# A change to a kernel

A Trainium2 kernel in Tile for eight cores. Each change is traced through the code before it is run; then its result is given, and at the end why.

## The inputs

From the reference program:

~~~python
D_MODEL = 1024
BATCH = 1
SEQ = 1024
DEPTH = 1
D_HEAD = 64
H_SB = 8
H_DSA = 8
H_IDX = 8
D_IDX = 32
SB_W = H_SB * D_HEAD
DSA_W = H_DSA * D_HEAD
IDX_QW = H_IDX * D_IDX
IN_COLS = 3 * SB_W + 3 * DSA_W + IDX_QW + D_IDX + H_IDX + 2 * D_MODEL
D_FF = 4 * D_MODEL
N_META = 16
BLOCK_Q = 128
K_SEL_MAX = 256
ROPE_THETA = 500000.0
RMS_EPS = 1e-6
kernel_name = "hybrid_stickbreak_dsa_gated"
_drawn_inputs = setup_float32
def setup_float32(seed: int = 0) -> dict:
    key = jax.random.key(0)
    ks = jax.random.split(key, 16)
    nrm = lambda k, shape, scale: jax.random.normal(k, shape, jnp.float32) * scale
    return {
        "x": nrm(ks[0], (BATCH, SEQ, D_MODEL), 1.0),
        "meta_tokens": nrm(ks[1], (N_META, D_MODEL), 1.0),
        "w_in": nrm(ks[2], (DEPTH, D_MODEL, IN_COLS), D_MODEL ** -0.5),
        "b_gate": nrm(ks[3], (DEPTH, 2 * D_MODEL), 0.1),
        "w_branch_sb": nrm(ks[4], (DEPTH, SB_W, D_MODEL), SB_W ** -0.5),
        "w_branch_dsa": nrm(ks[5], (DEPTH, DSA_W, D_MODEL), DSA_W ** -0.5),
        "w_out": nrm(ks[6], (DEPTH, D_MODEL, D_MODEL), D_MODEL ** -0.5),
        "g_mix_pre": 1.0 + nrm(ks[7], (DEPTH, D_MODEL), 0.02),
        "g_mix_post": 1.0 + nrm(ks[8], (DEPTH, D_MODEL), 0.02),
        "w_mlp_in": nrm(ks[9], (DEPTH, D_MODEL, D_FF), D_MODEL ** -0.5),
        "w_mlp_out": nrm(ks[10], (DEPTH, D_FF, D_MODEL), D_FF ** -0.5),
        "g_mlp_pre": 1.0 + nrm(ks[11], (DEPTH, D_MODEL), 0.02),
        "g_mlp_post": 1.0 + nrm(ks[12], (DEPTH, D_MODEL), 0.02),
    }
def setup_float32(seed=0):
    import zlib
    import numpy as np
    out = dict(_drawn_inputs(seed))
    spreads = {}
    factors = {'g_mix_post': 30.502, 'g_mlp_pre': 38.498, 'g_mlp_post': 63.238}
    for name, (base, spread) in spreads.items():
        noise = np.random.default_rng([zlib.crc32(name.encode()), seed]).standard_normal(out[name].shape)
        drawn = base * np.exp(spread * noise) if base else spread * noise
        out[name] = __import__('jax').numpy.asarray(drawn.astype(out[name].dtype))
    for name, factor in factors.items():
        out[name] = (out[name] * factor).astype(out[name].dtype)
    return out
def setup_inputs():
    return {k: jnp.asarray(v).astype(jnp.bfloat16) for k, v in setup_float32(0).items()}
~~~

## The kernel

This version passes the check below. Parts that the changes do not touch are left out, as marked.

~~~python
import contextlib
import numpy as np
import ml_dtypes
import concourse.bass as bass
import concourse.tile as tile
from concourse import mybir
from concourse.libnrt import PhysicalAddress, get_dma_mask_from_physical, logical_to_physical_core_id
BF = mybir.dt.bfloat16
F32 = mybir.dt.float32
AF = mybir.ActivationFunctionType
OP = mybir.AluOpType
AX = mybir.AxisListType
GROUPS = [list(range(8))]
T = 1040
NB = 9
NEG = -1e30
NIT = 13
def input_shard_spec():
    return {"x": (None, ("core_a", "core_b", "hbm"), None)}
def _tables():
    inv16 = 500000.0 ** (-np.arange(8) * (2.0 / 16))
    inv8 = 500000.0 ** (-np.arange(4) * (2.0 / 8))
# ... lines 23 to 25 left out
    def put(dst, pos, inv, at):
        h = len(inv)
        a = pos[:, None] * inv[None, :]
        dst[: len(pos), at:at + h] = np.cos(a)
        dst[: len(pos), at + h:at + 2 * h] = -np.sin(a)
        dst[: len(pos), at + 2 * h:at + 3 * h] = np.sin(a)
# ... lines 32 to 42 left out
    kt[0] = np.tile(np.cos(ang), (2, 1))
# ... lines 44 to 47 left out
def kernel(tc, ins, outs):
    nc = tc.nc
    V, S, P, G, SY = nc.vector, nc.scalar, nc.tensor, nc.gpsimd, nc.sync
    out = outs[0]
    tb = {k: nc.inline_tensor(v, name="tbl_" + k) for k, v in _tables().items()}
    es = contextlib.ExitStack()
    with es:
        sb = es.enter_context(tc.sbuf_pool(name="sb", bufs=1))
        wk = es.enter_context(tc.sbuf_pool(name="wk", bufs=2))
        e1cm = tc.sbuf_pool(name="e1", bufs=1)
        e1 = e1cm.__enter__()
        p1 = es.enter_context(tc.psum_pool(name="p1", bufs=2))
        p2cm = tc.psum_pool(name="p2", bufs=2)
        p2 = p2cm.__enter__()
        p3cm = tc.psum_pool(name="p3", bufs=1)
        p3 = p3cm.__enter__()
        def bank(shape=(128, 512), dt=F32):
            return p1.tile(list(shape), dt, name="bank")
        def big(shape=(128, 2, 512), dt=F32):
            return p2.tile(list(shape), dt, name="big")
        def acc2():
            return p3.tile([128, 2, 512], F32, name="acc2")
        def flat(pz):
            return pz[:].rearrange("p a b -> p (a b)")
        win = ins["w_in"][0]
        x = ins["x"][0]
        def wcols(a, n):
            return win[:, a:a + n].rearrange("(k p) c -> p k c", p=128)
        xo = sb.tile([128, 1024], BF, name="xo")
        SY.dma_start(xo[:], x)
        gbc = e1.tile([128, 1024], BF, name="gbc")
        SY.dma_start(gbc[:], ins["g_mix_pre"][0:1, :].broadcast_to([128, 1024]))
        bc = sb.tile([128, 384], BF, name="bc")
        SY.dma_start(bc[:], tb["bc"][:, :])
        ident, ntri, cmask = bc[:, 0:128], bc[:, 128:256], bc[:, 256:384]
        xm = e1.tile([16, 1024], BF, name="xm")
        wix = e1.tile([128, 8, 296], BF, name="wix")
# ... lines 85 to 87 left out
        ft = sb.tile([128, 80], F32, name="ft")
        SY.dma_start(ft[:], tb["ft"][bass.ds(pid, 1)].rearrange("o p s -> (o p) s"))
        cb = e1.tile([128, T], BF, name="cb")
        SY.dma_start(cb[:], tb["cb"][bass.ds(pid, 1)].rearrange("o p s -> (o p) s"))
        wh = e1.tile([128, 8, 336], BF, name="wh")
        def wdyn(seg):
            return win[:, bass.ds(pid * 64 + seg * 512, 64)].rearrange("(k p) c -> p k c", p=128)
        def whload(j):
            SY.dma_start(wh[:, :, 64 * j:64 * j + 64], wdyn((4, 2, 5, 0, 1)[j]))
        whload(0)
        whload(1)
        def ring(f, src):
            return sb.tile([128, 4096], BF, name="wst", bufs=5)
        def hold(ap, dep):
            G.tensor_copy(ap[0:1, 0:1], dep)
        def rcols(a, dep=None):
            t = ring(None, None)
            if dep is not None:
                hold(t, dep)
            t = t[:].rearrange("p (k c) -> p k c", c=512)
            SY.dma_start(t, wcols(a, 512))
            return t
        def rrows(wname, r0, pool=None):
            if pool is None:
                t = ring(None, None)
            else:
                t = pool.tile([128, 4096], BF, name="wsu", bufs=5)
            t = t[:].rearrange("p (k c) -> p k c", c=1024)
            SY.dma_start(t, ins[wname][0][r0:r0 + 512, :].rearrange("(k p) c -> p k c", p=128))
            return t
        mhalf = sb.tile([128, 1], F32, name="mhalf")
        G.memset(mhalf[:], -0.5)
        ones = sb.tile([128, 128], BF, name="ones")
        G.memset(ones[:], -1.0)
        qz = e1.tile([128, 8, 128], BF, name="qz")
        G.memset(qz[:], 0.0)
        vds = sb.tile([128, NB, 65], BF, name="vds")
        kall = sb.tile([128, 8, T], BF, name="kall")
        qdT = sb.tile([128, 8, 128], BF, name="qdT")
        junk = sb.tile([128, T], BF, name="junk")
        ENG = {mybir.EngineType.PE, mybir.EngineType.Activation, mybir.EngineType.DVE}
        hTo = sb.tile([128, 8, 128], BF, name="hTo")
        hTx = e1.tile([128, 8, 128], BF, name="hTx")
        hTm = e1.tile([128, 8, 16], BF, name="hTm")
        kro = e1.tile([128, 4, 32], BF, name="kro")
        kxo = e1.tile([128, 128], BF, name="kxo")
        qk = e1.tile([128, 8, 32], BF, name="qk")
        wixv = e1.tile([128, 8], F32, name="wixv")
        krm = e1.tile([16, 4, 32], BF, name="krm")
        kxm = e1.tile([128, 16], BF, name="kxm")
        rt = e1.tile([128, 8, 16], F32, name="rt")
        ssq = wk.tile([128, 2], F32, name="ssq")
        ssm = wk.tile([16, 2], F32, name="ssm")
        r = wk.tile([128, 1], F32, name="rsr", bufs=4)
        rm = wk.tile([128, 1], F32, name="rsr", bufs=4)
        xg0 = wk.tile([128, 1024], BF, name="xg0", tag="xn", bufs=3)
        h = wk.tile([128, 1024], BF, name="h", tag="xn", bufs=3)
        hm2 = wk.tile([128, 1024], BF, name="hm2", tag="xn", bufs=3)
        def rope(dst, ps, np_, heads, hd, half, at, rs=None):
            t1 = wk.tile([128, 9, 2, 8], F32, name="rp1")
            t2 = wk.tile([128, 9, 2, 8], F32, name="rp2")
# ... lines 149 to 151 left out
            def tab(o):
                return ft[:np_, at + o * half:at + (o + 1) * half].unsqueeze(1).broadcast_to([np_, heads, half])
            def mul(o, i0, t):
                if rs is None:
                    V.tensor_tensor(o, i0, t, OP.mult)
                else:
                    V.scalar_tensor_tensor(o, i0, rs, t, OP.mult, OP.mult)
# ... lines 159 to 166 left out
        def trh(src, j, np_=128):
            ps = bank([128, 4, 128], BF)
            for k in range(4):
                P.transpose(ps[:, k, :np_], src[:np_, 512 * j + 128 * k:512 * j + 128 * k + 128], ident[:np_, :np_])
            return ps
        pix = big()[:, 0, :]
        def pixm(k0, k1):
            for k in range(k0, k1):
                P.matmul(pix[:, 0:256], hTx[:, k, :], wix[:, k, 0:256], start=(k == 0), stop=False, skip_group_check=True)
                P.matmul(pix[:, 256:264], hTx[:, k, :], wix[:, k, 288:296], start=False, stop=(k == 7), skip_group_check=True)
        warm = e1.tile([128, 512], BF, name="warm", tag="qsT")
# ... lines 178 to 223 left out
        kxa = e1.tile([128, 8, 128], BF, name="kxa")
# ... lines 225 to 227 left out
        hT = [e1.tile([128, 8, 4, 128], BF, name=f"hT{j}") for j in range(2)]
# ... lines 229 to 236 left out
        wkk = e1.tile([128, 8, 80], BF, name="wkk")
# ... lines 238 to 241 left out
        d64 = wk.tile([128, 1], BF, name="d64")
# ... lines 243 to 249 left out
        kt = e1.tile([80, T], F32, name="kt")
# ... lines 251 to 255 left out
        bg = sb.tile([4, 512], BF, name="bg")
# ... lines 257 to 259 left out
        for nm in ("g_mix_post", "g_mlp_pre", "g_mlp_post"):
            t = sb.tile([128, 1024], BF, name="b" + nm)
# ... lines 262 to 269 left out
        CH = [(0, 16, 0), (16, 512, 0), (528, 512, 1)]
        def hmov(k, c):
            c0, w, j = c
            if w == 16:
                return hTm[:, k, :]
            return hT[k // 4][:, 4 * j:4 * j + 4, k % 4, :]
        G.tensor_copy(wkk[:, :, 0:64], wh[:, :, 0:64])
        G.tensor_copy(wkk[:, :, 64:80], wh[:, :, 320:336])
        kT = sb.tile([64, T], BF, name="kT")
        vT = e1.tile([128, T], BF, name="vT")
        acc = sb.tile([128, T], F32, name="acc")
        pzs, rls = {}, {}
        def sc(h):
            pzs[h] = acc2() if h % 3 == 2 else big()
            for j in range(2):
                P.matmul(pzs[h][:, j, :], qz[:, h, :], kxa[:, 4 * j:4 * j + 4, :], start=True,
                         stop=True)
        def rlu(h):
            rls[h] = wk.tile([128, 1024], F32, name="rl")
            S.activation(rls[h][:], flat(pzs[h]), AF.Relu)
        def ac(h):
            V.scalar_tensor_tensor(acc[:, 16:T], rls[h][:], wixv[:, h:h + 1], cb[:, 16:T] if h == 0 else acc[:, 16:T],
                                   OP.mult, OP.add)
        kps = {}
        def kmm(i, k0, k1):
            c0, w, _ = CH[i]
            if k0 == 0:
                kps[i] = bank()
            for k in range(k0, k1):
                P.matmul(kps[i][:80, :w], wkk[:, k, :], hmov(k, CH[i]), start=(k == 0), stop=(k == 7))
        def kev(i):
            c0, w, _ = CH[i]
            ps = kps[i]
            ra = wk.tile([80, 512], F32, name="ra")
            rb = wk.tile([16, 512], F32, name="rb")
            S.copy(ra[:, :w], ps[:80, :w])
            S.copy(kT[:, c0:c0 + w], ps[0:64, :w])
            G.tensor_tensor(rb[:, :w], ra[64:80, :w], kt[64:80, c0:c0 + w], OP.mult)
            G.tensor_tensor(ra[0:16, :w], ra[0:16, :w], kt[0:16, c0:c0 + w], OP.mult)
            G.tensor_tensor(kT[0:16, c0:c0 + w], ra[0:16, :w], rb[:, :w], OP.add)
        with tc.manual_schedule(engines=ENG):
# ... lines 311 to 326 left out
            for h in range(8):
                P.matmul(pst[:, h, :], qz[:, h, :], kxm[:], start=True, stop=True, skip_group_check=True)
            V.scalar_tensor_tensor(rt[:], pst[:], 0.0, wixv[:].unsqueeze(2).broadcast_to([128, 8, 16]), OP.max, OP.mult)
            V.tensor_reduce(acc[:, 0:16], rt[:].rearrange("p h m -> p m h"), AX.X, OP.add)
            rlu(2)
            ac(1)
# ... lines 333 to 358 left out
        mx = sb.tile([128, 4], F32, name="mx")
        steps = sb.tile([128, NIT + 2], F32, name="steps")
        cnt = sb.tile([128, 1], F32, name="cnt")
        u = sb.tile([128, 1], F32, name="u")
        V.tensor_reduce(mx[:, 0:1], acc[:], AX.X, OP.max)
        V.tensor_tensor_reduce(junk[:], cb[:], acc[:], 1.0, 0.0, OP.subtract, OP.max, mx[:, 1:2])
        V.tensor_tensor(mx[:, 2:3], mx[:, 0:1], mx[:, 1:2], OP.add)
        V.tensor_scalar(mx[:, 2:3], mx[:, 2:3], 1.0001, 1e-20, OP.mult, OP.add)
        V.tensor_scalar(steps[:], pw, mx[:, 2:3], None, OP.mult)
        base = wk.tile([128, 1], F32, name="base")
        V.tensor_tensor(base[:], steps[:, 0:1], mx[:, 1:2], OP.subtract)
        e = wk.tile([128, 1], F32, name="e")
        G.memset(e[:], 0.0)
        ge = junk
        for k in range(NIT):
            V.scalar_tensor_tensor(ge[:], acc[:], e[:], base[:].broadcast_to([128, T]), OP.subtract, OP.is_ge,
                                   accum_out=cnt[:])
            nb = wk.tile([128, 1], F32, name="base")
            V.scalar_tensor_tensor(nb[:], base[:], e[:], steps[:, k + 1:k + 2], OP.add, OP.subtract)
            base = nb
            e = wk.tile([128, 1], F32, name="e")
# ... lines 380 to 384 left out
        g1 = sb.tile([128, T], BF, name="g1")
        gm = sb.tile([128, T], BF, name="gm")
        M = sb.tile([128, T], BF, name="M")
        V.tensor_scalar(g1[:], acc[:], hi, None, OP.is_ge, OP.add, accum_out=cnt[:])
        V.scalar_tensor_tensor(ge[:], acc[:], lo, g1[:], OP.is_ge, OP.subtract)
        V.tensor_scalar(u[:], cnt[:], -1.0, 256.0, OP.mult, OP.add)
        V.tensor_scalar(gm[:], g1[:], -NEG, NEG, OP.mult, OP.add)
        V.tensor_tensor_scan(acc[:], ge[:], ge[:], 0.0, OP.add, OP.bypass)
        V.tensor_scalar(g1[:], ge[:], -NEG, None, OP.mult)
        V.scalar_tensor_tensor(ge[:], acc[:], u[:], g1[:], OP.is_le, OP.mult)
        V.tensor_tensor(M[:], ge[:], gm[:], OP.add)
        for c in CH:
            c0, w, j = c
            ps = bank() if w == 16 else big()[:, 0, :]
            for k in range(8):
                P.matmul(ps[:, :w], wh[:, k, 64:192], hmov(k, c), start=(k == 0), stop=(k == 7))
            S.copy(vT[:, c0:c0 + w], ps[:, :w])
        qr = e1.tile([128, 8, 64], BF, name="qr")
        prs = e1.tile([128, 8, 2, 8], F32, name="prs")
        qt = [e1.tile([128, 8, 2, 8], F32, name=f"qt{j}") for j in range(2)]
        ksT = e1.tile([128, T], BF, name="ksT")
        L8 = e1.tile([128, 1024], BF, name="L8")
        at8 = e1.tile([128, 1024], BF, name="at8")
        G.tensor_copy(ksT[64:65, 0:1], dep)
        G.memset(ksT[64:128], 0.0)
        for t in (L8, at8):
            hold(t, d64[0:1, 0:1])
            G.memset(t[:], 0.0)
        vsb = e1.tile([128, NB, 2, 64], BF, name="vsb")
        G.memset(vsb[:, 8], 0.0)
        for b0 in (0, 4, 8):
            nb = min(4, NB - b0)
            n = 128 if b0 < 8 else 16
            ps = bank([128, 4, 128], BF)
            for j in range(nb):
                b = b0 + j
                s0 = 0 if b == 8 else 16 + 128 * b
                P.transpose(ps[:n, j, :], vT[:, s0:s0 + n], ident)
            S.copy(vsb[:n, b0:b0 + nb], ps[:n, :nb, 0:64].unsqueeze(2).broadcast_to([n, nb, 2, 64]))
            S.copy(vds[:n, b0:b0 + nb, 0:64], ps[:n, :nb, 64:128])
        vall = sb.tile([128, 8, NB * 65], BF, name="vall")
        with tc.collective(replica_groups=GROUPS, shared_outs=[kall[0:64], vall[:]], sems=1, stream="kv") as cc:
            n1 = cc.remote_dma_broadcast_einops(kall[0:64], kT[:], remote_sem=cc.sems[0], repeat="R p f -> S p R f")
            n2 = cc.remote_dma_broadcast_einops(vall[:], vds[:].rearrange("p b c -> p (b c)"), remote_sem=cc.sems[0],
                                                repeat="R p f -> S p R f")
            cc.wait_inc(cc.sems[0], n1 + n2, acquire=[kall[0:64], vall[:]])
        pq = bank()
        for k in range(8):
            P.matmul(pq[:], hTo[:, k, :], wqd[:, k, :], start=(k == 0), stop=(k == 7))
        S.copy(qr[:, :, 16:], pq[:].rearrange("p (h d) -> p h d", d=64)[:, :, 16:])
        S.copy(prs[:], pq[:].rearrange("p (h d) -> p h d", d=64)[:, :, 0:16].rearrange("p h (a d) -> p h a d", a=2))
        for j in range(2):
            G.tensor_tensor(qt[0][:, :, j], prs[:, :, j], ft[:, 12:20].unsqueeze(1).broadcast_to([128, 8, 8]), OP.mult)
# ... lines 438 to 441 left out
        for t in range(4):
            P.transpose(pt[:, t, :], qr[:, 2 * t:2 * t + 2, :].rearrange("p a d -> p (a d)"), ident)
        qv = qdT[0:64].rearrange("p (t e) q -> p e t q", e=2)
        S.mul(qv[:, 0], pt[0:64], 0.125)
        S.mul(qv[:, 1], pt[64:128], 0.125)
        G.tensor_copy(kall[64:65, :, 0:1], qr[64:65, 0, 0:1].unsqueeze(1).broadcast_to([1, 8, 1]))
        for r in range(8):
            G.memset(kall[64:128, r, :], 1.0)
        tg = sb.tile([128, 2048], BF, name="tg")
        gps = {}
        def gmm(j, k0, k1):
            if k0 == 0:
                gps[j] = bank()
            for k in range(k0, min(k1, 8)):
                P.matmul(gps[j][:], hTo[:, k, :], wg[j][:, k, :], start=(k == 0), stop=False)
            if k1 == 9:
                P.matmul(gps[j][:], ident[0:4, j:j + 1].broadcast_to([4, 128]), bg[:], start=False, stop=True)
        def gev(j, bias=None):
            S.activation(tg[:, 512 * j:512 * j + 512], gps[j][:], AF.Tanh, scale=0.5, bias=zb[:] if bias is None else bias)
        gmm(0, 0, 9)
        gev(0, 0.0)
        vmb = sb.tile([128, 2, 4, 65], BF, name="vmb")
        G.memset(vmb[:], 0.0)
        for h in range(8):
            SY.dma_start(vmb[16 * h:16 * h + 16, h // 4, h % 4, :], vall[0:16, h, 65 * 8:65 * 9])
        qsT = e1.tile([128, 1024], BF, name="qsT")
        for c in CH:
            c0, w, j = c
            ps = bank() if w == 16 else big()[:, 0, :]
            for k in range(8):
                P.matmul(ps[:, :w], wh[:, k, 192:320], hmov(k, c), start=(k == 0), stop=(k == 7))
            if w > 16:
                S.copy(qsT[:, c0 - 16:c0 - 16 + w], ps[:, :w])
            S.mul(ksT[0:64, c0:c0 + w], ps[64:128, :w], 0.125)
        def blk(b):
            return (128, 128 * b, 16 + 128 * b) if b < 8 else (128, 0, 0)
        order = list(range(7, -1, -1)) + [8]
        L, Lc = [None] * NB, [None] * NB
        def halves(q0):
            for j in (1, 0):
                s0, s1 = max(q0, 512 * j), 512 * j + 512
                if s0 < s1:
                    yield j, s0, s1
        zlast = [None]
        def zmm(pz, b, last):
            n, q0, k0 = blk(b)
            for j, s0, s1 in halves(q0):
                diag = b < 8 and s0 == q0
                zi = P.matmul(pz[:n, j, s0 - 512 * j:512], ksT[:, k0:k0 + n], qsT[:, s0:s1],
                              start=True, stop=last and not diag, skip_group_check=True)
                zlast[0] = getattr(zi, "ins", zi)
                if diag:
                    P.matmul(pz[:n, j, s0 - 512 * j:s0 - 512 * j + 128], ident, cmask,
                             start=False, stop=last, skip_group_check=True)
        for i, b in enumerate(order):
            n, q0, k0 = blk(b)
            w = 1024 - q0
            pz = big()
            zmm(pz, b, True)
            L[b] = e1.tile([128, w], BF, name=f"L{b}")
            S.activation(L[b][:n], flat(pz)[:n, q0:1024], AF.Softplus)
            if b < 7:
                Lc[b] = e1.tile([128, w - 128], BF, name=f"Lc{b}")
                up = L[7][:] if b == 6 else None
                if b == 6:
                    G.tensor_tensor(Lc[b][:], L[b][:, 128:], L[7][:], OP.add)
                else:
                    G.tensor_tensor(Lc[b][:, 0:128], L[b][:, 128:256], L[b + 1][:, 0:128], OP.add)
                    G.tensor_tensor(Lc[b][:, 128:], L[b][:, 256:], Lc[b + 1][:], OP.add)
            if b == 0:
                break
        n, q0, k0 = blk(8)
        pz = big()
        zmm(pz, 8, True)
        L[8] = L8
        S.activation(L8[:16], flat(pz)[:16], AF.Softplus)
        zb = sb.tile([128, 1], F32, name="zb")
        S.mul(zb[:], L8[:, 0:1], 0.0)
        nmh = sb.tile([128, 8], F32, name="nmh")
        nm2 = sb.tile([128, 8], F32, name="nm2")
        nm0 = sb.tile([128, 3], F32, name="nm0")
        tt = sb.tile([128, 8, 16], F32, name="tt")
        osb = acc2()
        pzs, ats, zms, zh, pes, pts, pTs, st, zt, xt = {}, {}, {}, {}, {}, {}, {}, {}, {}, {}
        pst = None
        def zp(b, mid=None):
            n, q0, k0 = blk(b)
            pz = pzs[b] = big()
            nx = 0 if b == 8 else b + 1
            for j, s0, s1 in halves(q0):
                diag = b < 8 and s0 == q0
                P.matmul(pz[:n, j, s0 - 512 * j:512], ksT[:, k0:k0 + n], qsT[:, s0:s1], start=True, stop=False,
                         skip_group_check=True)
                if diag:
                    P.matmul(pz[:n, j, s0 - 512 * j:s0 - 512 * j + 128], ident, cmask, start=False, stop=False,
                             skip_group_check=True)
                if nx < 8:
                    x0 = 128 * nx
                    if x0 >= s0 and x0 < s1:
                        P.matmul(pz[:n, j, x0 - 512 * j:x0 - 512 * j + 128], ones[:, :n], L[nx][:, 0:128],
                                 start=False, stop=False, skip_group_check=True)
                    y0 = max(x0 + 128, s0)
                    if nx < 7 and y0 < s1:
                        P.matmul(pz[:n, j, y0 - 512 * j:512], ones[:, :n], Lc[nx][:, y0 - x0 - 128:s1 - x0 - 128],
                                 start=False, stop=False, skip_group_check=True)
                P.matmul(pz[:n, j, s0 - 512 * j:512], ntri[:n, :n], L[b][:n, s0 - q0:s1 - q0],
                         start=False, stop=True, skip_group_check=True)
                if mid and j == 1:
                    mid()
        def ex(b):
            n, q0, k0 = blk(b)
            at = ats[b] = at8 if b == 8 else wk.tile([128, 1024], BF, name="at", tag="xn", bufs=3)
            m = 16 if b == 8 else 128
            S.activation(at[:m, 0:1024 - q0], flat(pzs[b])[:m, q0:1024], AF.Exp)
        def ob(b):
            n, q0, k0 = blk(b)
            for j, s0, s1 in halves(q0):
                P.matmul(osb[:, j, s0 - 512 * j:512], vsb[:n, b].rearrange("p a d -> p (a d)"), ats[b][:n, s0 - q0:s1 - q0],
                         start=(b == 7 and j == 1) or (b == 3 and j == 0), stop=(b == 8), skip_group_check=True)
        def zhalf(h, j):
            zh[h, j] = bank()
            P.matmul(zh[h, j][:], qdT[:, h, :], kall[:, h, 16 + 512 * j:528 + 512 * j], start=True, stop=True)
        def zhmax(h, j):
            if j == 0:
                if h < 2:
                    zms[h] = wk.tile([128, 1024], F32, name="rl")
                else:
                    zms[h] = sb.tile([128, T], F32, name="zm2", tag="acc")[:, 0:1024]
            V.tensor_tensor_reduce(zms[h][:, 512 * j:512 * j + 512], zh[h, j][:], M[:, 16 + 512 * j:528 + 512 * j], -1.0,
                                   nm2[:, h:h + 1] if j == 0 else nm0[:, h:h + 1], OP.add, OP.min,
                                   nm0[:, h:h + 1] if j == 0 else nmh[:, h:h + 1])
        def zexp(h):
            if h % 4 < 2:
                pes[h] = sb.tile([128, T], BF, name="pe", tag=("gm", "g1")[h % 4])
            else:
                pes[h] = lt.tile([128, 1024], BF, name="pe", bufs=2)
            S.activation(pes[h][:, 0:1024], zms[h][:, 0:1024], AF.Exp, bias=nmh[:, h:h + 1], scale=-1.0)
        with tc.manual_schedule(engines=ENG):
            gmm(1, 0, 9)
# ... lines 581 to 601 left out
            for h in range(8):
                P.matmul(pst[:, h, 0:16], qdT[:, h, :], kall[:, h, 0:16], start=True, stop=True, skip_group_check=True)
            V.tensor_tensor(tt[:], pst[:, :, 0:16], M[:, 0:16].unsqueeze(1).broadcast_to([128, 8, 16]), OP.add)
            V.tensor_reduce(nm2[:], tt[:], AX.X, OP.max)
            V.tensor_scalar(nm2[:], nm2[:], -1.0, None, OP.mult)
            zhalf(0, 0)
            zhmax(0, 0)
# ... lines 609 to 614 left out
            ex(1)
            zexp(0)
            ob(2)
            zhalf(1, 1)
            zhmax(1, 1)
            zp(0, lambda: (zhalf(2, 0), zhmax(2, 0)))
            ex(0)
            zexp(1)
            ob(1)
            zhalf(2, 1)
            zhmax(2, 1)
            zp(8)
            ex(8)
            ob(0)
            ob(8)
            osend = wk.tile([128, 8, 128], BF, name="osend", tag="xn", bufs=3)
            S.copy(osend[:].rearrange("p s i -> p (s i)"), flat(osb))
        e1cm.__exit__(None, None, None)
        p3cm.__exit__(None, None, None)
        p2cm.__exit__(None, None, None)
        p5 = es.enter_context(tc.psum_pool(name="p5", bufs=2, reuse_waits="tile"))
        p6cm = tc.psum_pool(name="p6", bufs=2, reuse_waits="tile")
        p6 = p6cm.__enter__()
        lt = es.enter_context(tc.sbuf_pool(name="lt", bufs=1, reuse_waits="tile"))
        def w1cols(f, pool=None):
            if pool is None:
                t = ring(None, None)[:].rearrange("p (k c) -> p k c", c=512)
            else:
                t = pool.tile([128, 4096], BF, name="wsu", bufs=5)
                hold(t, os2[0:1, 0, 0:1])
                t = t[:].rearrange("p (k c) -> p k c", c=512)
            SY.dma_start(t, ins["w_mlp_in"][0][:, 512 * f:512 * f + 512].rearrange("(k p) c -> p k c", p=128))
            return t
        wo = [rrows("w_out", 0), rrows("w_out", 512)]
        w1 = {0: w1cols(0)}
        def fp(nm):
            return lt.tile([128, 1024], F32, name=nm, tag="f4", bufs=3)
        def b2(nm):
            return lt.tile([128, 1024], BF, name=nm, tag="b2", bufs=3)
        ods = [p5.tile([128, 512], F32, name="od") for _ in range(2)]
        odn = lt.tile([128, 8, 64], BF, name="odn")
        rc = lt.tile([128, 2, 4], F32, name="rc")
        odv = [t[:, 0:260].rearrange("p (h c) -> p h c", c=65) for t in ods]
        odT = lt.tile([128, 4, 128], BF, name="odT")
        m1 = b2("m1")
        def zmat(h):
            zt[h] = p6.tile([128, 2, 512], F32, name="big")
            for j in range(2):
                P.matmul(zt[h][:, j, :], qdT[:, h, :], kall[:, h, 16 + 512 * j:528 + 512 * j], start=True, stop=True)
        def zmax(h):
            zms[h] = fp("zm")
            V.tensor_tensor_reduce(zms[h][:], flat(zt[h]), M[:, 16:T], -1.0, nm2[:, h:h + 1], OP.add, OP.min, nmh[:, h:h + 1])
        def tr(h):
            pts[h] = bank([128, 8, 128], BF)
            for b in range(8):
                P.transpose(pts[h][:, b, :], pes[h][:, 128 * b:128 * b + 128], ident)
            pTs[h] = lt.tile([128, 8, 128], BF, name="pT", bufs=2)
        def evict_a(h):
            S.copy(pTs[h][:, 0:4], pts[h][:, 0:4])
        def evict_v(h):
            V.tensor_copy(pTs[h][:, 4:8], pts[h][:, 4:8])
        def av(h):
            for b in range(8):
                P.matmul(ods[h // 4][:, 65 * (h % 4):65 * (h % 4) + 65], pTs[h][:, b, :], vall[:, h, 65 * b:65 * b + 65],
                         start=(h % 4 == 0 and b == 0), stop=False, skip_group_check=True)
        def fin0():
            V.tensor_tensor(tt[:], tt[:], nmh[:].unsqueeze(2).broadcast_to([128, 8, 16]), OP.add)
            st[0] = lt.tile([128, 8, 16], BF, name="pm")
            S.activation(st[0][:], tt[:], AF.Exp)
        def fin1():
            ptm = bank([128, 128], BF)
            P.transpose(ptm[:], st[0][:].rearrange("p h m -> p (h m)"), ident)
            st[1] = lt.tile([128, 128], BF, name="pmT")
            V.tensor_copy(st[1][:], ptm[:])
        def fin2(a):
            hs = slice(4 * a, 4 * a + 4)
            P.matmul(ods[a][:, 0:260], st[1][:], vmb[:, a].rearrange("p h c -> p (h c)"), start=False, stop=True,
                     skip_group_check=True)
            V.reciprocal(rc[:, a], odv[a][:, :, 64])
            V.tensor_tensor(odn[:, hs, :], odv[a][:, :, 0:64], rc[:, a, :].unsqueeze(2).broadcast_to([128, 4, 64]), OP.mult)
        def fin3(a):
            ps = bank([128, 2, 128], BF)
            for t in range(2):
                P.transpose(ps[:, t, :], odn[:, 4 * a + 2 * t:4 * a + 2 * t + 2, :].rearrange("p h d -> p (h d)"), ident)
            S.copy(odT[:, 2 * a:2 * a + 2], ps[:])
        def xmm(a, j, ts):
            for t in ts:
                P.matmul(xt[a][j][:], (os2, odT)[a][:, t, :], (wbs, wbd)[a][:, t, 512 * j:512 * j + 512], start=(t == 0),
                         stop=(t == 3))
        gpm = wk.tile([128, 1024], BF, name="gpm", tag="ra")
        hold(gpm, nm2[0:1, 0:1])
        G.tensor_tensor(gpm[:], gpo[:], gmb[:], OP.mult)
        osT = sb.tile([128, 8, 128], BF, name="osT")
        with tc.collective(replica_groups=GROUPS, shared_outs=[osT[:]], sems=1, stream="os") as cc:
            n1 = cc.remote_dma_broadcast_einops(osT[:], osend[:], remote_sem=cc.sems[0], rearrange="R p S i -> S p R i")
            cc.wait_inc(cc.sems[0], n1, acquire=[osT[:]])
        os2 = sb.tile([128, 4, 128], BF, name="os2")
        ov = osT[:].rearrange("p (t e) i -> p e t i", e=2)
        G.tensor_copy(os2[0:64], ov[0:64, 0])
        G.tensor_copy(os2[64:128], ov[64:128, 1])
        for f in range(1, 6):
            w1[f] = w1cols(f, lt)
        for f in (6, 7):
            w1[f] = None
        m2 = b2("m2")
        with tc.manual_schedule(engines=ENG):
            zmat(3)
            zexp(2)
            tr(0)
            zmat(4)
            zmax(3)
            evict_a(0)
            evict_v(0)
            zexp(3)
            tr(1)
            av(0)
            zmat(5)
            zmax(4)
            evict_a(1)
            evict_v(1)
            zexp(4)
            tr(2)
            av(1)
            zmat(6)
            zmax(5)
            evict_a(2)
            evict_v(2)
            zexp(5)
            tr(3)
            av(2)
            zmat(7)
            zmax(6)
            evict_a(3)
            evict_v(3)
            zexp(6)
            tr(4)
            av(3)
            zmax(7)
            evict_a(4)
            evict_v(4)
            zexp(7)
            fin0()
            p6cm.__exit__(None, None, None)
            p4 = es.enter_context(tc.psum_pool(name="p4", bufs=4, reuse_waits="tile"))
            xt[0] = [p4.tile([128, 512], F32, name="half") for _ in range(2)]
            xt[1] = [p4.tile([128, 512], F32, name="half") for _ in range(2)]
            tr(5)
            av(4)
            V.tensor_copy(pTs[5][:], pts[5][:])
            tr(6)
            av(5)
            evict_a(6)
            evict_v(6)
            tr(7)
            fin1()
            av(6)
            evict_a(7)
            evict_v(7)
            fin2(0)
            xmm(0, 0, range(4))
            av(7)
            fin2(1)
            xmm(0, 1, range(4))
            fin3(0)
            for j in range(2):
                V.scalar_tensor_tensor(m1[:, 512 * j:512 * j + 512], tg[:, 512 * j:512 * j + 512], 1.0, xt[0][j][:], OP.add,
                                       OP.mult)
            for j in range(2):
                xmm(1, j, range(2))
            fin3(1)
            mTp = [p4.tile([128, 512], F32, name="half") for _ in range(2)]
            def mtr(j, src, last):
                for k in range(4):
                    P.matmul(mTp[j][:, 128 * k:128 * k + 128], src[:, 512 * j + 128 * k:512 * j + 128 * k + 128], ident,
                             start=(not last and k == 0), stop=last, skip_group_check=True)
            xmm(1, 0, range(2, 4))
            mtr(0, m1, False)
            mtr(1, m1, False)
            xmm(1, 1, range(2, 4))
            for j in range(2):
                sl = slice(512 * j, 512 * j + 512)
                V.scalar_tensor_tensor(m2[:, sl], tg[:, 1024 + 512 * j:1536 + 512 * j], 1.0, xt[1][j][:], OP.add, OP.mult)
        for f in (6, 7):
            w1[f] = w1cols(f)
        CS = [(0, 512), (512, 768), (768, 1024)]
        def tri():
            return [p4.tile([128, 512], F32, name="half") for _ in range(3)]
        w2 = [rrows("w_mlp_out", 512 * f, lt if f >= 3 else None) for f in range(8)]
        ssq = wk.tile([128, 4], F32, name="ssq4")
        xg = b2("xg")
        G.tensor_tensor(xg[:], xo[:], gmb[:], OP.mult)
        mT = lt.tile([128, 8, 128], BF, name="mT", tag="pT", bufs=2)
        tx, v, h2 = fp("tx"), fp("v"), fp("h2")
        mm_ = wk.tile([128, 1], F32, name="rsm")
        r = wk.tile([128, 1], F32, name="rsr", bufs=4)
        hn = b2("hn")
        sq = lt.tile([128, 2], F32, name="sq")
        px = tri()
        def pxm(j, kk):
            a, b = CS[j]
            for k in range(4 * kk, 4 * kk + 4):
                P.matmul(px[j][:, 0:b - a], mT[:, k, :], wo[kk][:, k - 4 * kk, a:b], start=(k == 0), stop=(k == 7))
        def trn(src, k0, k1):
            ps = bank([128, 4, 128], BF)
            for k in range(k0, k1):
                P.transpose(ps[:, k - k0, :], src[:, 128 * k:128 * k + 128], ident)
            return ps[:, 0:k1 - k0, :]
        def stat(j):
            a, b = CS[j]
            S.activation(junk[:, a:b], px[j][:, 0:b - a], AF.Square, scale=1.0 / 32, accum_out=ssq[:, j:j + 1])
        def vtx(dst, g, j):
            a, b = CS[j]
            V.tensor_tensor(dst[:, a:b], px[j][:, 0:b - a], g[:, a:b], OP.mult)
        hnT = lt.tile([128, 8, 128], BF, name="hnT", tag="pT", bufs=2)
        ps0 = None
        KQ = [(0, 2), (2, 4), (4, 8)]
        def mlp0(k0, k1):
            for f in range(4):
                for k in range(k0, k1):
                    P.matmul(ps0[:, 128 * f:128 * f + 128], w1[0][:, k, 128 * f:128 * f + 128], hnT[:, k, :],
                             start=(k == 0 and f == 0), stop=(k == 7), skip_group_check=True)
        with tc.manual_schedule(engines=ENG):
            mtr(0, m2, True)
            S.mul(mT[:, 0:4].rearrange("p k q -> p (k q)"), mTp[0][:], 0.5)
            pxm(0, 0)
            mtr(1, m2, True)
            S.mul(mT[:, 4:8].rearrange("p k q -> p (k q)"), mTp[1][:], 0.5)
            pxm(1, 0)
            pxm(2, 0)
            pxm(0, 1)
            stat(0)
            G.tensor_scalar(ssq[:, 3:4], ssq[:, 0:1], 1e-6, None, OP.add)
            vtx(v, gpm, 0)
            pxm(1, 1)
            stat(1)
            vtx(v, gpm, 1)
            G.tensor_tensor(ssq[:, 3:4], ssq[:, 1:2], ssq[:, 3:4], OP.add)
            pxm(2, 1)
            stat(2)
            G.tensor_tensor(mm_[:], ssq[:, 2:3], ssq[:, 3:4], OP.add)
            G.tensor_tensor(r[:], mm_[:], mhalf[:], OP.pow)
            vtx(v, gpm, 2)
            pss = []
            for i, (k0, k1) in enumerate(KQ):
                sl = slice(128 * k0, 128 * k1)
                V.scalar_tensor_tensor(hn[:, sl], v[:, sl], r[:], xg[:, sl], OP.mult, OP.add)
                if i == 2:
                    ps0 = bank()
                    mlp0(0, 2)
                ps = trn(hn, k0, k1)
                S.copy(hnT[:, k0:k1], ps)
            mlp0(2, 4)
            mlp0(4, 8)
# ... lines 868 to 873 left out
        uT = lt.tile([128, 32, 128], BF, name="uT")
        for f4 in range(8):
            ps = bank() if f4 else ps0
            for f in range(4 if f4 else 0):
                for k in range(8):
                    P.matmul(ps[:, 128 * f:128 * f + 128], w1[f4][:, k, 128 * f:128 * f + 128], hnT[:, k, :],
                             start=(k == 0), stop=(k == 7))
            rl = wk.tile([128, 512], BF, name="rlu", bufs=2)
            S.activation(rl[:], ps[:], AF.Relu)
            V.tensor_tensor(uT[:, 4 * f4:4 * f4 + 4, :].rearrange("p f q -> p (f q)"), rl[:], rl[:], OP.mult)
        pf = tri()
        ssq = wk.tile([128, 3], F32, name="ssq3")
        tx = fp("tx2")
        def down(f4_, j):
            a, b = CS[j]
            for f in range(4):
                P.matmul(pf[j][:, 0:b - a], uT[:, 4 * f4_ + f, :], w2[f4_][:, f, a:b],
                         start=(f4_ == 0 and f == 0), stop=(f4_ == 7 and f == 3))
        m = wk.tile([128, 1], F32, name="rsm")
        r = wk.tile([128, 1], F32, name="rsr", bufs=4)
        c0 = wk.tile([128, 1], F32, name="c0")
        c1 = wk.tile([128, 1], F32, name="c1")
        ov = out[0].rearrange("(c i) d -> i c d", c=8)
        ots, oalls = [], []
        ott = [lt.tile([128, 512], BF, name=f"ot{j}", tag=("odn", "odT")[j]) for j in range(2)]
        for f in range(6):
            for j in range(3):
                down(f, j)
        with tc.manual_schedule(engines=ENG):
            for j, (a, b) in enumerate(CS):
                down(6, j)
                down(7, j)
                S.activation(junk[:, a:b], pf[j][:, 0:b - a], AF.Square, scale=1.0 / 32, accum_out=ssq[:, j:j + 1])
                if j == 2:
                    V.tensor_tensor(m[:], ssq[:, 2:3], c1[:], OP.add)
                    G.tensor_tensor(r[:], m[:], mhalf[:], OP.pow)
                V.tensor_tensor(tx[:, a:b], pf[j][:, 0:b - a], gmo[:, a:b], OP.mult)
                if j == 0:
                    V.tensor_tensor(c0[:], ssq[:, 0:1], sq[:, 1:2], OP.add)
                if j == 1:
                    V.tensor_tensor(c1[:], ssq[:, 1:2], c0[:], OP.add)
            for j in range(4):
                sl = slice(256 * j, 256 * j + 256)
                ots.append(ott[j // 2][:, 256 * (j % 2):256 * (j % 2) + 256])
                oalls.append(kall[:, :, sl])
                V.scalar_tensor_tensor(ots[j], tx[:, sl], r[:], h2[:, sl], OP.mult, OP.add)
        with tc.collective(replica_groups=GROUPS, shared_outs=oalls, sems=4, stream="o") as cc:
# ... lines 921 to 932 left out
        for j in range(4):
            SY.dma_start(ov[:, :, 256 * j:256 * j + 256], oalls[j])
~~~

## The check

Each version is built for the chip and then run in the instruction-level simulator with its race detector on. The run must end, and the outputs must be finite and agree with the reference within bounds. A version can fail by a data race, a semaphore race, a deadlock, NaN or inf, wrong values, a read of memory that it has not written, or a refusal by the build. The simulator fills memory that was never written with NaN and refuses most reads of bytes that still belong to an earlier tile. Tile gives a tile its slot at its first write; tiles of one tag take their slots in the order in which the code first writes them, while other ready work may be reordered; a deadlock over slots is found when the kernel is built.

## Change 1, to the kernel above

~~~diff
--- before.py
+++ after.py
@@ -521,7 +521,12 @@
         nm2 = sb.tile([128, 8], F32, name="nm2")
         nm0 = sb.tile([128, 3], F32, name="nm0")
         tt = sb.tile([128, 8, 16], F32, name="tt")
-        osb = acc2()
+        p3cm.__exit__(None, None, None)
+        p2cm.__exit__(None, None, None)
+        p5 = es.enter_context(tc.psum_pool(name="p5", bufs=2, reuse_waits="tile"))
+        p2cm = tc.psum_pool(name="p2b", bufs=2, reuse_waits="tile")
+        p2 = p2cm.__enter__()
+        osb = [p5.tile([128, 512], F32, name="od") for _ in range(2)]
         pzs, ats, zms, zh, pes, pts, pTs, st, zt, xt = {}, {}, {}, {}, {}, {}, {}, {}, {}, {}
         pst = None
         def zp(b, mid=None):
@@ -556,17 +561,25 @@
         def ob(b):
             n, q0, k0 = blk(b)
             for j, s0, s1 in halves(q0):
-                P.matmul(osb[:, j, s0 - 512 * j:512], vsb[:n, b].rearrange("p a d -> p (a d)"), ats[b][:n, s0 - q0:s1 - q0],
+                P.matmul(osb[j][:, s0 - 512 * j:512], vsb[:n, b].rearrange("p a d -> p (a d)"), ats[b][:n, s0 - q0:s1 - q0],
                          start=(b == 7 and j == 1) or (b == 3 and j == 0), stop=(b == 8), skip_group_check=True)
+        def zmt(h):
+            if h % 3 < 2:
+                return wk.tile([128, 1024], F32, name="rl")
+            return sb.tile([128, T], F32, name="zm2", tag="acc")[:, 0:1024]
+        def zmat(h):
+            zt[h] = big()
+            for j in range(2):
+                P.matmul(zt[h][:, j, :], qdT[:, h, :], kall[:, h, 16 + 512 * j:528 + 512 * j], start=True, stop=True)
+        def zmax(h):
+            zms[h] = zmt(h)
+            V.tensor_tensor_reduce(zms[h][:, 0:1024], flat(zt[h]), M[:, 16:T], -1.0, nm2[:, h:h + 1], OP.add, OP.min, nmh[:, h:h + 1])
         def zhalf(h, j):
             zh[h, j] = bank()
             P.matmul(zh[h, j][:], qdT[:, h, :], kall[:, h, 16 + 512 * j:528 + 512 * j], start=True, stop=True)
         def zhmax(h, j):
             if j == 0:
-                if h < 2:
-                    zms[h] = wk.tile([128, 1024], F32, name="rl")
-                else:
-                    zms[h] = sb.tile([128, T], F32, name="zm2", tag="acc")[:, 0:1024]
+                zms[h] = zmt(h)
             V.tensor_tensor_reduce(zms[h][:, 512 * j:512 * j + 512], zh[h, j][:], M[:, 16 + 512 * j:528 + 512 * j], -1.0,
                                    nm2[:, h:h + 1] if j == 0 else nm0[:, h:h + 1], OP.add, OP.min,
                                    nm0[:, h:h + 1] if j == 0 else nmh[:, h:h + 1])
@@ -626,27 +639,27 @@
             zp(8)
             ex(8)
             ob(0)
+            zmat(3)
+            zmax(3)
             ob(8)
+            e1cm.__exit__(None, None, None)
+            lt = es.enter_context(tc.sbuf_pool(name="lt", bufs=1, reuse_waits="tile"))
+            w1 = {f: lt.tile([128, 4096], BF, name="wsu", bufs=5)[:].rearrange("p (k c) -> p k c", c=512) for f in range(1, 6)}
+            zexp(2)
+            zmat(4)
+            zmax(4)
             osend = wk.tile([128, 8, 128], BF, name="osend", tag="xn", bufs=3)
-            S.copy(osend[:].rearrange("p s i -> p (s i)"), flat(osb))
-        e1cm.__exit__(None, None, None)
-        p3cm.__exit__(None, None, None)
-        p2cm.__exit__(None, None, None)
-        p5 = es.enter_context(tc.psum_pool(name="p5", bufs=2, reuse_waits="tile"))
-        p6cm = tc.psum_pool(name="p6", bufs=2, reuse_waits="tile")
-        p6 = p6cm.__enter__()
-        lt = es.enter_context(tc.sbuf_pool(name="lt", bufs=1, reuse_waits="tile"))
-        def w1cols(f, pool=None):
-            if pool is None:
-                t = ring(None, None)[:].rearrange("p (k c) -> p k c", c=512)
-            else:
-                t = pool.tile([128, 4096], BF, name="wsu", bufs=5)
-                hold(t, os2[0:1, 0, 0:1])
-                t = t[:].rearrange("p (k c) -> p k c", c=512)
-            SY.dma_start(t, ins["w_mlp_in"][0][:, 512 * f:512 * f + 512].rearrange("(k p) c -> p k c", p=128))
-            return t
+            for j in range(2):
+                S.copy(osend[:, 4 * j:4 * j + 4].rearrange("p s i -> p (s i)"), osb[j][:])
+        def w1load(f):
+            SY.dma_start(w1[f], ins["w_mlp_in"][0][:, 512 * f:512 * f + 512].rearrange("(k p) c -> p k c", p=128))
+        def w1cols(f):
+            w1[f] = ring(None, None)[:].rearrange("p (k c) -> p k c", c=512)
+            w1load(f)
         wo = [rrows("w_out", 0), rrows("w_out", 512)]
-        w1 = {0: w1cols(0)}
+        w1cols(0)
+        for f in (1, 2):
+            w1load(f)
         def fp(nm):
             return lt.tile([128, 1024], F32, name=nm, tag="f4", bufs=3)
         def b2(nm):
@@ -657,13 +670,6 @@
         odv = [t[:, 0:260].rearrange("p (h c) -> p h c", c=65) for t in ods]
         odT = lt.tile([128, 4, 128], BF, name="odT")
         m1 = b2("m1")
-        def zmat(h):
-            zt[h] = p6.tile([128, 2, 512], F32, name="big")
-            for j in range(2):
-                P.matmul(zt[h][:, j, :], qdT[:, h, :], kall[:, h, 16 + 512 * j:528 + 512 * j], start=True, stop=True)
-        def zmax(h):
-            zms[h] = fp("zm")
-            V.tensor_tensor_reduce(zms[h][:], flat(zt[h]), M[:, 16:T], -1.0, nm2[:, h:h + 1], OP.add, OP.min, nmh[:, h:h + 1])
         def tr(h):
             pts[h] = bank([128, 8, 128], BF)
             for b in range(8):
@@ -707,54 +713,35 @@
         osT = sb.tile([128, 8, 128], BF, name="osT")
         with tc.collective(replica_groups=GROUPS, shared_outs=[osT[:]], sems=1, stream="os") as cc:
             n1 = cc.remote_dma_broadcast_einops(osT[:], osend[:], remote_sem=cc.sems[0], rearrange="R p S i -> S p R i")
+            for f in range(3, 6):
+                hold(w1[f][:, 0, :], osend[0:1, 0, 0:1])
             cc.wait_inc(cc.sems[0], n1, acquire=[osT[:]])
         os2 = sb.tile([128, 4, 128], BF, name="os2")
         ov = osT[:].rearrange("p (t e) i -> p e t i", e=2)
         G.tensor_copy(os2[0:64], ov[0:64, 0])
         G.tensor_copy(os2[64:128], ov[64:128, 1])
-        for f in range(1, 6):
-            w1[f] = w1cols(f, lt)
-        for f in (6, 7):
-            w1[f] = None
+        for f in range(3, 6):
+            w1load(f)
         m2 = b2("m2")
         with tc.manual_schedule(engines=ENG):
-            zmat(3)
-            zexp(2)
             tr(0)
-            zmat(4)
-            zmax(3)
             evict_a(0)
             evict_v(0)
             zexp(3)
-            tr(1)
-            av(0)
-            zmat(5)
-            zmax(4)
-            evict_a(1)
-            evict_v(1)
-            zexp(4)
-            tr(2)
-            av(1)
-            zmat(6)
-            zmax(5)
-            evict_a(2)
-            evict_v(2)
-            zexp(5)
-            tr(3)
-            av(2)
-            zmat(7)
-            zmax(6)
-            evict_a(3)
-            evict_v(3)
-            zexp(6)
-            tr(4)
-            av(3)
-            zmax(7)
-            evict_a(4)
-            evict_v(4)
-            zexp(7)
+            for h in range(1, 5):
+                tr(h)
+                av(h - 1)
+                if h < 4:
+                    zmat(h + 4)
+                    zmax(h + 4)
+                if h < 3:
+                    evict_a(h)
+                    evict_v(h)
+                else:
+                    V.tensor_copy(pTs[h][:], pts[h][:])
+                zexp(h + 3)
             fin0()
-            p6cm.__exit__(None, None, None)
+            p2cm.__exit__(None, None, None)
             p4 = es.enter_context(tc.psum_pool(name="p4", bufs=4, reuse_waits="tile"))
             xt[0] = [p4.tile([128, 512], F32, name="half") for _ in range(2)]
             xt[1] = [p4.tile([128, 512], F32, name="half") for _ in range(2)]
@@ -763,15 +750,14 @@
             V.tensor_copy(pTs[5][:], pts[5][:])
             tr(6)
             av(5)
-            evict_a(6)
-            evict_v(6)
+            S.copy(pTs[6][:], pts[6][:])
             tr(7)
             fin1()
+            V.tensor_copy(pTs[7][:], pts[7][:])
+            xmm(0, 0, range(2))
             av(6)
-            evict_a(7)
-            evict_v(7)
             fin2(0)
-            xmm(0, 0, range(4))
+            xmm(0, 0, range(2, 4))
             av(7)
             fin2(1)
             xmm(0, 1, range(4))
@@ -795,7 +781,7 @@
                 sl = slice(512 * j, 512 * j + 512)
                 V.scalar_tensor_tensor(m2[:, sl], tg[:, 1024 + 512 * j:1536 + 512 * j], 1.0, xt[1][j][:], OP.add, OP.mult)
         for f in (6, 7):
-            w1[f] = w1cols(f)
+            w1cols(f)
         CS = [(0, 512), (512, 768), (768, 1024)]
         def tri():
             return [p4.tile([128, 512], F32, name="half") for _ in range(3)]
@@ -851,8 +837,7 @@
             G.tensor_tensor(ssq[:, 3:4], ssq[:, 1:2], ssq[:, 3:4], OP.add)
             pxm(2, 1)
             stat(2)
-            G.tensor_tensor(mm_[:], ssq[:, 2:3], ssq[:, 3:4], OP.add)
-            G.tensor_tensor(r[:], mm_[:], mhalf[:], OP.pow)
+            G.tensor_scalar(r[:], ssq[:, 2:3], ssq[:, 3:4], mhalf[:], OP.add, OP.pow)
             vtx(v, gpm, 2)
             pss = []
             for i, (k0, k1) in enumerate(KQ):
@@ -905,8 +890,7 @@
                 down(7, j)
                 S.activation(junk[:, a:b], pf[j][:, 0:b - a], AF.Square, scale=1.0 / 32, accum_out=ssq[:, j:j + 1])
                 if j == 2:
-                    V.tensor_tensor(m[:], ssq[:, 2:3], c1[:], OP.add)
-                    G.tensor_tensor(r[:], m[:], mhalf[:], OP.pow)
+                    G.tensor_scalar(r[:], ssq[:, 2:3], c1[:], mhalf[:], OP.add, OP.pow)
                 V.tensor_tensor(tx[:, a:b], pf[j][:, 0:b - a], gmo[:, a:b], OP.mult)
                 if j == 0:
                     V.tensor_tensor(c0[:], ssq[:, 0:1], sq[:, 1:2], OP.add)
~~~

### Trace

1. The diff, hunk by hunk.
 - Set-up of the stick-breaking output: `p3` and `p2` close earlier; `p5` (2 "od" banks) and `p2b` (two 2-bank "big" slots) open; `osb` becomes two `od` tiles.
 - `ob`, `zmt`, `zmat`, `zmax`, `zhmax`: `osb[j]`; score buffers on tags `rl` and `acc`.
 - Tail of the manual schedule ahead of the collective "os": `zmat(3)`, `zmax(3)`, early close of `e1`, open of `lt`, five `wsu` tiles, `zexp(2)`, `zmat(4)`, `zmax(4)`, two copies into `osend`; `w1load` added and `w1cols` rewritten.
 - Old `zmat`/`zmax` on `p6` and `f4` removed.
 - Collective "os": three `hold` calls inside; `w1load(3..5)` after.
 - The next manual schedule: a loop over heads, whole-tile evictions, `xmm(0, 0)` split.
 - `w1cols(f)` for 6 and 7; two GpSimd add-then-pow fusions.

2. PSUM count. Before: `p1` 2 + `p2` 4 + `p3` 2 = 8 banks. After the swap: `p1` 2 + `p5` 2 + `p2b` 4 = 8. Later `p2cm.__exit__` frees 4 and `p4` takes 4. The Trainium skill gives 8 banks of 2 KiB per partition, so every phase fits. `p2b` sits above `p5` and leaves before `p4` enters, so the nesting is last in, first out.

3. Does anything still use the closed pools? `big` reads the name `p2` at call time, and `p2 = p2cm.__enter__()` rebinds it in the same function. The last read of an old `p2` tile is `S.activation(L8[:16], flat(pz)[:16], AF.Softplus)`, ahead of the exits. Printed uses of `acc2` end with `sc`. Lines 581-601 and 609-614 are left out; a call of `acc2` there, once `ob(7)` had written the old `osb`, would have met the single slot held by it. The new pools carry `reuse_waits="tile"`, so their tiles wait on the old accessors.

4. Accumulation in `osb`. For j=1 the first matmul is b=7 (columns 384:512, start); for j=0 it is b=3 (q0=384, columns 384:512, start). Each `osb[j]` is its own bank. The skill's PSUM page says a start clears bits over the whole bank, so b=2 (256:512) adds on 384:512 and overwrites 256:384. b=0 reaches all columns. Stop comes at b=8. The arithmetic is that of a two-bank tile.

5. Who reuses the `od` slots? Order of first writes: `osb[1]` at `ob(7)`, `osb[0]` at `ob(3)`, then `ods[0]` at `av(0)` and `ods[1]` at `av(4)`. Is `osb` still needed at `av(0)`? Its readers are the two `S.copy(osend[:, 4 * j:4 * j + 4]...)`, issued earlier on ScalarE, and Tile makes `av(0)` wait. Could the two first writes swap against the tile() order? Two slots, both free, so either assignment works. The halves map: columns 512j..512j+511 are s = 4j..4j+3 with 128 i each, equal to the old flat copy.

6. "big" slots at the tail. `zp(0)` and `zp(8)` fill both. `zmat(3)` takes the slot of `zp(0)`, freed by `ex(0)`; `zmat(4)` that of `zp(8)`, freed by `ex(8)`; both are emitted earlier. `zmat(5)` follows `zmax(3)`, `zmat(7)` follows `zmax(5)`. No wait points forward.

7. Score buffers. `zmt`: heads 0,1,3,4,6,7 use `rl` (2 slots), heads 2,5 use `acc` (1 slot). `zmax(3)` needs `zexp(0)`; `zmax(4)` needs `zexp(1)`; `zmax(5)` at loop h=1 needs `zexp(2)`; `zmax(6)` at h=2 needs `zexp(3)`, placed before the loop; `zmax(7)` at h=3 needs `zexp(4)`, emitted at h=1. Suppose the order were off by one: h=3 runs `zmat(7)`, `zmax(7)`, then `zexp(6)`, and reading of `zms[4]` ended two trips before. Closed for each head.

8. Exponential tiles. `pes[4]` takes tag `gm` after `tr(0)`, `pes[5]` tag `g1` after `tr(1)`; `pes[2]`, `pes[3]`, `pes[6]`, `pes[7]` share two `lt` slots. `zexp(6)` at h=3 follows `tr(2)`; `zexp(7)` at h=4 follows `tr(3)`. All eight `pes` are written before their `tr`: `tr(4)` reads `zexp(4)` from h=1, `tr(5)` to `tr(7)` come after the loop.

9. Early `e1` close. Which reads of `e1` bytes come after it? `ob(8)`, reading `at8` and `vsb`, is emitted just before. Afterwards come `zexp(2)` (`rl`/`acc`, `nmh`, `lt`), `zmat(4)` (`qdT`, `kall`, in `sb`), `zmax(4)` (`M`, `nm2`, `sb`) and the `osend` copies (`p5`, `wk`). None touches `e1`. `lt` exists before `zexp(2)` names it. Its printed tags stay the same, with the same buffer counts, so no growth shows.

10. The `wsu` tag: five slots. First writes are `w1load(1)`, `w1load(2)`, then holds on 3,4,5; `w2[3..7]` come as sixth to tenth and wait for the matmuls reading `w1[1..5]`. Those do not read `w2`, so there is no cycle. The hold operand `w1[f][:, 0, :]` is [128, 512], its corner [1,1]; `osend[0:1, 0, 0:1]` is [1,1] in SBUF, legal for GpSimd. `w1load(3..5)` overwrites the held element, a write-after-write that Tile tracks.

11. Can the holds inside the collective stall? They need `osend` (ScalarE, earlier) and former `e1` bytes, whose readers end at `ob(8)`. None needs `osT`, so the send and the wait are not circular. `xmm(0, 0, range(2))` on TensorE waits for `os2`, ahead of `av(6)`; `osend` was finished in the previous schedule, and no core's send needs `av(6)`. No cross-core cycle.

12. Transposes and `pT`. `bank` has 2 slots. `tr(7)` uses that of `pts[5]`, read by the V copy; `fin1` uses that of `pts[6]`, read by `S.copy(pTs[6][:], pts[6][:])`, emitted before. The copy into `pTs[7]` needs `av(5)` done, emitted before `tr(7)`. At h=3 and h=4 the whole-tile V copies need `av(1)` and `av(2)`, both earlier. All eight blocks are written in every case.

13. `xmm(0, 0)` split: t=0 starts in its own "half" bank, `av(6)` and `fin2(0)` touch `ods`, then t=2,3 continue with stop at 3. No start hits that bank between.

14. GpSimd fusion: `(ssq2 + ssq3) ^ -0.5` with `mhalf` set to -0.5; both pointer scalars are F32 [128,1] in SBUF. `ssq[:, 3:4]` holds sums 0 and 1 plus 1e-6. In the tail, `c1` holds ssq 0, 1 and `sq[:, 1:2]`, and `r` is the same power. `mm_` and `m` are now never written, and no printed line reads them. `pow` already runs on GpSimd as a tensor op; the skill does not list its scalar-operand limits, a small doubt left.

15. Remaining names: `w1[0]`, `w1[6]`, `w1[7]` are set by `w1cols` through the ring in the old order, and 1..5 by the dict. `p6` and `os2` are not named before definition.

16. Forecast: no fault followed from the printed lines. The riskiest new access is `zmax(7)` over the slot of `zms[4]`, together with the early reuse of `e1`; the former is closed by `zexp(h + 3)` at h=1, the latter by `ob(8)` standing ahead of `e1cm.__exit__`. The residual risks are the holds inside the collective and the builder's view of the fused power. A pass is expected.

Verdict before the run: it passes the check (chance of passing: 80 in 100).

### Result

The version was refused by the build.

~~~text
AssertionError: tensor_scalar on nc.gpsimd: op0=add and op1=pow must each be one of bypass, add, subtract, mult, max, min, is_equal, is_gt, is_ge, is_le, is_lt, the Pool engine's TENSOR_SCALAR op set (neuron-cc: NCC_IXCG966 "Instruction engine check failed (Pool)"; a bit-vector op pair is a Vector-engine-only form there, NCC_IBIR766). not_equal and the bit-vector ops run on nc.vector.tensor_scalar; divide, pow, mod and abs_max on neither engine's tensor_scalar
~~~

## Trying a fix

The message refuses a `tensor_scalar` on `nc.gpsimd` with op0=add and op1=pow: pow is outside the Pool set it lists, and it says that pow runs on neither engine's `tensor_scalar`. Change 1 wrote this pair twice, once with `ssq[:, 3:4]` and once with `c1[:]`, each in place of an add followed by `G.tensor_tensor(..., mhalf[:], OP.pow)`. Step 14 checked the arithmetic and took the old `pow` as support, but the old form is `tensor_tensor`, which the passing kernel builds. A repair can form the sum first and raise it with that instruction; it is needed at both places, since the second would be refused next. Moving the fused line to the Vector engine would not do. The tiles `mm_` and `m` are still allocated, so the two split pairs can return as they stood.

~~~diff
--- before.py
+++ after.py
@@ -838,5 +838,6 @@
             pxm(2, 1)
             stat(2)
-            G.tensor_scalar(r[:], ssq[:, 2:3], ssq[:, 3:4], mhalf[:], OP.add, OP.pow)
+            G.tensor_tensor(mm_[:], ssq[:, 2:3], ssq[:, 3:4], OP.add)
+            G.tensor_tensor(r[:], mm_[:], mhalf[:], OP.pow)
             vtx(v, gpm, 2)
             pss = []
@@ -891,5 +892,6 @@
                 S.activation(junk[:, a:b], pf[j][:, 0:b - a], AF.Square, scale=1.0 / 32, accum_out=ssq[:, j:j + 1])
                 if j == 2:
-                    G.tensor_scalar(r[:], ssq[:, 2:3], c1[:], mhalf[:], OP.add, OP.pow)
+                    V.tensor_tensor(m[:], ssq[:, 2:3], c1[:], OP.add)
+                    G.tensor_tensor(r[:], m[:], mhalf[:], OP.pow)
                 V.tensor_tensor(tx[:, a:b], pf[j][:, 0:b - a], gmo[:, a:b], OP.mult)
                 if j == 0:
~~~

Both power steps return to instructions that the passing version built, with the same values and no new tile or byte. `c1` is written at j=1, before its read at j=2, so the Vector order stays sound. The refusal came before any run, so a fault in the rest of the change may still be hidden: the early close of `e1`, the holds inside the collective, or the new slot orders. The traced waits all point backwards, so a pass is likelier. Chance of passing: 80 in 100.

The patched version passed the check.

The run confirms that the refusal is gone and that the rest of change 1 passes the check; the patched version was not run on a chip. The patch cures the fault for the check. It gives up only the two fused powers: at each place two instructions stand again where the change had one. The two hunks were tested together, so neither is proven alone.

## Why change 1 failed

The op set of an instruction is fixed per engine and per instruction form: a Pool `tensor_scalar` may take `add`, but not `pow`. The rule comes from the build's own message. Before the change these lines were protected because the power was a `tensor_tensor` against `mhalf[:]`, a form to which that list does not apply, with the add as a separate instruction.

On a chip. The build refuses this version, so no program exists and nothing reaches a chip.

The trace in hindsight. Step 14 went wrong. It checked dtype, shape and values of the fused lines, then closed with "`pow` already runs on GpSimd as a tensor op" and called the scalar-operand limits "a small doubt left". That carried legality from `tensor_tensor` to `tensor_scalar`, two instructions with separate op sets. The printed code held a warning: its GpSimd powers are `tensor_tensor` against a tile filled by `G.memset(mhalf[:], -0.5)`, each after a separate add, although `G.tensor_scalar` was already used for an add. That shape suggests an avoided form, though it does not prove the op list. Step 16 then named "the builder's view of the fused power" as a residual risk, and the verdict still gave 80.

The suspicions that steps 5 to 13 raised and closed concern lines that the patched version keeps, and it passed the check.

To carry over. When a change moves an op to another instruction form or engine, or fuses several ops into one instruction, check each op against the op set of the new form on its engine. GpSimd accepts `pow` in `tensor_tensor`, while the build refuses it in `tensor_scalar` on GpSimd and on the Vector engine alike.
